# Filler matmuls on the Tensor engine in the routing phase and before the first expert group

A Trainium2 kernel in raw Bass, reviewed for correctness before it was run.

## The reference

~~~python
import math
import jax, jax.numpy as jnp
from jax import lax
import numpy as np
D_MODEL = 1024
BATCH = 1
SEQ = 256
DEPTH = 2
N_A_LAYERS = DEPTH // 2
N_B_LAYERS = DEPTH - N_A_LAYERS
HG_HEADS = 8
HG_DK = D_MODEL // HG_HEADS
HG_DV = D_MODEL // HG_HEADS
HG_KEY = HG_HEADS * HG_DK
HG_VAL = HG_HEADS * HG_DV
HG_CHUNK = 64
ATT_HEADS = 8
ATT_HD = D_MODEL // ATT_HEADS
ATT_SCALE = ATT_HD ** -0.5
MOBA_BLOCK = 256
MOBA_TOPK = 3
Q_CHUNK = 16
NUM_BUCKETS = 32
MAX_DISTANCE = 1024
N_GROUPS = 4
EXPERTS_PER_GROUP = 8
N_EXPERTS = N_GROUPS * EXPERTS_PER_GROUP
EXPERT_TOPK = 2
EXPERT_FF = D_MODEL // 2
ROW_BLOCK = 128
EPS = 1e-6
kernel_name = 'hgrn2_moba_yoco_hmoe'
def rms_norm(x, w):
    xf = x.astype(jnp.float32)
    y = xf * lax.rsqrt(jnp.mean(xf * xf, axis=-1, keepdims=True) + EPS)
    return (y * w.astype(jnp.float32)).astype(x.dtype)
def _to_chunks(t, n_heads):
    b, l, _ = t.shape
    return t.reshape(b, l // HG_CHUNK, HG_CHUNK, n_heads, -1).transpose(1, 0, 3, 2, 4)
def _gla_chunk_step(state, inp):
    q, k, v, log_f = inp
    b = jnp.cumsum(log_f, axis=2)
    causal = jnp.tril(jnp.ones((HG_CHUNK, HG_CHUNK), dtype=bool))[:, :, None]
    diff = b[:, :, :, None, :] - b[:, :, None, :, :]
    decay = jnp.where(causal, jnp.exp(jnp.where(causal, diff, 0.0)), 0.0)
    scores = jnp.einsum('bhtsd,bhsd->bhts', q[:, :, :, None, :] * decay, k)
    o = (jnp.einsum('bhts,bhsv->bhtv', scores, v)
         + jnp.einsum('bhtd,bhdv->bhtv', q * jnp.exp(b), state))
    b_last = b[:, :, -1, :]
    k_dec = k * jnp.exp(b_last[:, :, None, :] - b)
    state = jnp.exp(b_last)[..., None] * state + jnp.einsum('bhsd,bhsv->bhdv', k_dec, v)
    return state, o
def hgrn2_mixer(h, w_in, lower_bound, o_norm, w_out):
    bsz, seqlen, _ = h.shape
    proj = h @ w_in
    q, f_logit, i, g = jnp.split(proj, [HG_KEY, 2 * HG_KEY, 2 * HG_KEY + HG_VAL], axis=-1)
    lb = lower_bound.astype(jnp.float32)
    f = lb + (1.0 - lb) * jax.nn.sigmoid(f_logit.astype(jnp.float32))
    log_f = jnp.log(f)
    k = 1.0 - f
    qs = _to_chunks(q.astype(jnp.float32) * HG_DK ** -0.5, HG_HEADS)
    ks = _to_chunks(k, HG_HEADS)
    vs = _to_chunks(i.astype(jnp.float32), HG_HEADS)
    gs = _to_chunks(log_f, HG_HEADS)
    state0 = jnp.zeros((bsz, HG_HEADS, HG_DK, HG_DV), jnp.float32)
    _, o = lax.scan(_gla_chunk_step, state0, (qs, ks, vs, gs))
    o = o.transpose(1, 0, 3, 2, 4).reshape(bsz, seqlen, HG_HEADS, HG_DV)
    gate = jax.nn.silu(g.astype(jnp.float32).reshape(bsz, seqlen, HG_HEADS, HG_DV))
    o = rms_norm(o, o_norm) * gate
    return o.reshape(bsz, seqlen, HG_VAL).astype(h.dtype) @ w_out
def shared_kv(mem, kv_norm, w_kv, k_norm):
    bsz, seqlen, _ = mem.shape
    n_blocks = -(-seqlen // MOBA_BLOCK)
    pad = n_blocks * MOBA_BLOCK - seqlen
    kv = rms_norm(mem, kv_norm) @ w_kv
    k, v = jnp.split(kv, 2, axis=-1)
    k = rms_norm(k.reshape(bsz, seqlen, ATT_HEADS, ATT_HD), k_norm)
    v = v.reshape(bsz, seqlen, ATT_HEADS, ATT_HD)
    def to_blocks(t):
        t = jnp.pad(t, ((0, 0), (0, pad), (0, 0), (0, 0)))
        return t.reshape(bsz, n_blocks, MOBA_BLOCK, ATT_HEADS, ATT_HD).transpose(0, 3, 1, 2, 4)
    k_blocks = to_blocks(k)
    v_blocks = to_blocks(v)
    k_mean = jnp.mean(k_blocks.astype(jnp.float32), axis=3).astype(k.dtype)
    return k_blocks, v_blocks, k_mean
def t5_bucket(dist):
    n = jnp.maximum(dist, 0)
    max_exact = NUM_BUCKETS // 2
    log_ratio = (jnp.log(jnp.maximum(n, max_exact).astype(jnp.float32) / max_exact)
                 / math.log(MAX_DISTANCE / max_exact))
    large = max_exact + (log_ratio * (NUM_BUCKETS - max_exact)).astype(jnp.int32)
    large = jnp.minimum(large, NUM_BUCKETS - 1)
    return jnp.where(n < max_exact, n, large)
def moba_mixer(h, w_q, q_norm, w_o, k_blocks, v_blocks, k_mean, rel_bias):
    bsz, seqlen, _ = h.shape
    n_blocks = k_blocks.shape[2]
    topk = min(MOBA_TOPK, n_blocks)
    q = rms_norm((h @ w_q).reshape(bsz, seqlen, ATT_HEADS, ATT_HD), q_norm)
    q = q.transpose(0, 2, 1, 3)
    bias_tab = rel_bias.astype(jnp.float32)
    b_ix = jnp.arange(bsz)[:, None, None, None]
    h_ix = jnp.arange(ATT_HEADS)[None, :, None, None]
    key_off = jnp.arange(MOBA_BLOCK)
    def attend(c):
        start = c * Q_CHUNK
        blk = start // MOBA_BLOCK
        q_c = lax.dynamic_slice_in_dim(q, start, Q_CHUNK, axis=2)
        q_pos = start + jnp.arange(Q_CHUNK)
        gate = jnp.einsum('bhqd,bhnd->bhqn', q_c, k_mean, preferred_element_type=jnp.float32)
        gate = jnp.where(jnp.arange(n_blocks) < blk, gate, -jnp.inf)
        _, sel = lax.top_k(gate, topk)
        valid = jnp.arange(topk) < blk
        k_sel = k_blocks[b_ix, h_ix, sel]
        v_sel = v_blocks[b_ix, h_ix, sel]
        s_sel = jnp.einsum('bhqd,bhqnkd->bhqnk', q_c, k_sel,
                           preferred_element_type=jnp.float32) * ATT_SCALE
        dist_sel = q_pos[None, None, :, None, None] - (sel[..., None] * MOBA_BLOCK + key_off)
        s_sel = s_sel + bias_tab[t5_bucket(dist_sel), h_ix[..., None]]
        s_sel = jnp.where(valid[:, None], s_sel, -jnp.inf)
        k_own = lax.dynamic_index_in_dim(k_blocks, blk, axis=2, keepdims=False)
        v_own = lax.dynamic_index_in_dim(v_blocks, blk, axis=2, keepdims=False)
        s_own = jnp.einsum('bhqd,bhkd->bhqk', q_c, k_own,
                           preferred_element_type=jnp.float32) * ATT_SCALE
        dist_own = q_pos[:, None] - (blk * MOBA_BLOCK + key_off)[None, :]
        s_own = s_own + bias_tab[t5_bucket(dist_own)].transpose(2, 0, 1)
        s_own = jnp.where(dist_own >= 0, s_own, -jnp.inf)
        logits = jnp.concatenate([s_sel.reshape(bsz, ATT_HEADS, Q_CHUNK, topk * MOBA_BLOCK), s_own], axis=-1)
        p = jax.nn.softmax(logits, axis=-1).astype(v_blocks.dtype)
        p_sel = p[..., :topk * MOBA_BLOCK].reshape(bsz, ATT_HEADS, Q_CHUNK, topk, MOBA_BLOCK)
        p_own = p[..., topk * MOBA_BLOCK:]
        return (jnp.einsum('bhqnk,bhqnkd->bhqd', p_sel, v_sel)
                + jnp.einsum('bhqk,bhkd->bhqd', p_own, v_own))
    o = lax.map(attend, jnp.arange(seqlen // Q_CHUNK))
    o = o.transpose(1, 0, 3, 2, 4).reshape(bsz, seqlen, ATT_HEADS * ATT_HD)
    return o @ w_o
def hier_moe(h, w_group, b_group, w_expert, b_expert, w_in, w_out):
    bsz, seqlen, d = h.shape
    ht = h.reshape(-1, d)
    n_tok = ht.shape[0]
    g_logits = (ht @ w_group).astype(jnp.float32) + b_group.astype(jnp.float32)
    g_prob = jax.nn.softmax(g_logits, axis=-1)
    g_idx = jnp.argmax(g_logits, axis=-1)
    g_w = jnp.take_along_axis(g_prob, g_idx[:, None], axis=1)
    e_logits = ((ht @ w_expert).astype(jnp.float32) + b_expert.astype(jnp.float32)).reshape(
        n_tok, N_GROUPS, EXPERTS_PER_GROUP)
    e_logits = jnp.take_along_axis(e_logits, g_idx[:, None, None], axis=1)[:, 0]
    top_p, top_i = lax.top_k(jax.nn.softmax(e_logits, axis=-1), EXPERT_TOPK)
    weights = g_w * (top_p / jnp.sum(top_p, axis=-1, keepdims=True))
    expert_id = (g_idx[:, None] * EXPERTS_PER_GROUP + top_i).astype(jnp.int32)
    flat_id = expert_id.reshape(-1)
    flat_w = weights.reshape(-1)
    n_assign = flat_id.shape[0]
    order = jnp.argsort(flat_id)
    sorted_id = flat_id[order]
    token_of = order // EXPERT_TOPK
    counts = jnp.bincount(flat_id, length=N_EXPERTS).astype(jnp.int32)
    padded = (counts + ROW_BLOCK - 1) // ROW_BLOCK * ROW_BLOCK
    seg_start = jnp.cumsum(counts) - counts
    pad_end = jnp.cumsum(padded)
    pad_start = pad_end - padded
    dest = pad_start[sorted_id] + jnp.arange(n_assign, dtype=jnp.int32) - seg_start[sorted_id]
    n_rb = -(-n_assign // ROW_BLOCK) + N_EXPERTS
    cap = n_rb * ROW_BLOCK
    row_token = jnp.zeros((cap,), jnp.int32).at[dest].set(token_of.astype(jnp.int32))
    x_buf = ht[row_token].reshape(n_rb, ROW_BLOCK, d)
    block_expert = jnp.minimum(
        jnp.searchsorted(pad_end, jnp.arange(n_rb, dtype=jnp.int32) * ROW_BLOCK, side='right'),
        N_EXPERTS - 1)
    def expert_block(args):
        xb, e = args
        hu = xb @ w_in[e]
        return (jax.nn.silu(hu[:, :EXPERT_FF]) * hu[:, EXPERT_FF:]) @ w_out[e]
    y_buf = lax.map(expert_block, (x_buf, block_expert)).reshape(cap, d)
    y = y_buf[dest] * flat_w[order][:, None].astype(y_buf.dtype)
    out = jnp.zeros_like(ht).at[token_of].add(y)
    return out.reshape(bsz, seqlen, d)
def setup_inputs(seed: int = 0) -> dict:
    key = jax.random.key(seed)
    ks = jax.random.split(key, 24)
    def nrm(k, shape, scale):
        return jax.random.normal(k, shape, jnp.float32) * scale
    res = (2.0 * DEPTH) ** -0.5
    return {
        'x': nrm(ks[0], (BATCH, SEQ, D_MODEL), 1.0),
        'mix_norm': 1.0 + nrm(ks[1], (DEPTH, D_MODEL), 0.05),
        'ffn_norm': 1.0 + nrm(ks[2], (DEPTH, D_MODEL), 0.05),
        'hg_w_in': nrm(ks[3], (N_A_LAYERS, D_MODEL, 2 * HG_KEY + 2 * HG_VAL), D_MODEL ** -0.5),
        'hg_lb': nrm(ks[4], (N_A_LAYERS + 1, HG_KEY), 0.5),
        'hg_o_norm': 1.0 + nrm(ks[5], (N_A_LAYERS, HG_DV), 0.05),
        'hg_w_out': nrm(ks[6], (N_A_LAYERS, HG_VAL, D_MODEL), HG_VAL ** -0.5 * res),
        'kv_norm': 1.0 + nrm(ks[7], (D_MODEL,), 0.05),
        'w_kv': nrm(ks[8], (D_MODEL, 2 * ATT_HEADS * ATT_HD), D_MODEL ** -0.5),
        'k_norm': 1.0 + nrm(ks[9], (ATT_HD,), 0.05),
        'att_w_q': nrm(ks[10], (N_B_LAYERS, D_MODEL, ATT_HEADS * ATT_HD), D_MODEL ** -0.5),
        'q_norm': 1.0 + nrm(ks[11], (N_B_LAYERS, ATT_HD), 0.05),
        'att_w_o': nrm(ks[12], (N_B_LAYERS, ATT_HEADS * ATT_HD, D_MODEL), (ATT_HEADS * ATT_HD) ** -0.5 * res),
        'rel_bias': nrm(ks[13], (NUM_BUCKETS, ATT_HEADS), 0.5),
        'moe_w_group': nrm(ks[14], (DEPTH, D_MODEL, N_GROUPS), D_MODEL ** -0.5),
        'moe_b_group': nrm(ks[15], (DEPTH, N_GROUPS), 0.01),
        'moe_w_expert': nrm(ks[16], (DEPTH, D_MODEL, N_EXPERTS), D_MODEL ** -0.5),
        'moe_b_expert': nrm(ks[17], (DEPTH, N_EXPERTS), 0.01),
        'moe_w_in': nrm(ks[18], (DEPTH, N_EXPERTS, D_MODEL, 2 * EXPERT_FF), D_MODEL ** -0.5),
        'moe_w_out': nrm(ks[19], (DEPTH, N_EXPERTS, EXPERT_FF, D_MODEL), EXPERT_FF ** -0.5 * res),
    }
def reference(x, mix_norm, ffn_norm, hg_w_in, hg_lb, hg_o_norm, hg_w_out, kv_norm, w_kv, k_norm,
              att_w_q, q_norm, att_w_o, rel_bias, moe_w_group, moe_b_group, moe_w_expert,
              moe_b_expert, moe_w_in, moe_w_out):
    lower_bounds = jnp.cumsum(jax.nn.softmax(hg_lb.astype(jnp.float32), axis=0), axis=0)
    k_blocks = v_blocks = k_mean = None
    for layer in range(DEPTH):
        hmix = rms_norm(x, mix_norm[layer])
        if layer < N_A_LAYERS:
            x = x + hgrn2_mixer(hmix, hg_w_in[layer], lower_bounds[layer], hg_o_norm[layer], hg_w_out[layer])
        else:
            j = layer - N_A_LAYERS
            x = x + moba_mixer(hmix, att_w_q[j], q_norm[j], att_w_o[j], k_blocks, v_blocks, k_mean, rel_bias)
        x = x + hier_moe(rms_norm(x, ffn_norm[layer]), moe_w_group[layer], moe_b_group[layer],
                         moe_w_expert[layer], moe_b_expert[layer], moe_w_in[layer], moe_w_out[layer])
        if layer == N_A_LAYERS - 1:
            k_blocks, v_blocks, k_mean = shared_kv(x, kv_norm, w_kv, k_norm)
    return x
_drawn_inputs = setup_inputs
def setup_inputs(seed=0):
    import zlib
    import numpy as np
    out = dict(_drawn_inputs(seed))
    spreads = {}
    factors = {'kv_norm': 4.582,
     'k_norm': 8.0,
     'q_norm': 5.829,
     'moe_b_group': 6.703,
     'moe_b_expert': 5.332}
    for name, (base, spread) in spreads.items():
        noise = np.random.default_rng([zlib.crc32(name.encode()), seed]).standard_normal(out[name].shape)
        drawn = base * np.exp(spread * noise) if base else spread * noise
        out[name] = __import__('jax').numpy.asarray(drawn.astype(out[name].dtype))
    for name, factor in factors.items():
        out[name] = (out[name] * factor).astype(out[name].dtype)
    return out
~~~

## The kernel before

This version passed the check below.

Parts that the change does not touch are left out, as marked.

~~~python
import concourse.bass as bass
from concourse import mybir
from contextlib import ExitStack
FP32 = mybir.dt.float32
I32 = mybir.dt.int32
U8 = mybir.dt.uint8
ALU = mybir.AluOpType
ACT = mybir.ActivationFunctionType
AX = mybir.AxisListType
P = 128
T = 256
TT = T // P
D = 1024
KD = D // P
H = 8
LEVELS = 7
NG, EG = 4, 8
E = NG * EG
FF = 512
KF = FF // P
EPS = 1e-6
QSCALE = float(P) ** -0.5
VG = [(1, 0), (0, 0), (1, 1), (0, 1), (1, 2), (1, 3), (0, 2), (0, 3)]
BLK = 32
CAP = 32
GRP = P // BLK
QUADS = E // GRP
QC = 3 * GRP
EXTRAS = 2
RING = 8
UN = 2
ITERS = QUADS // UN
TURNS = QC * UN // RING
MAXPASS = T // CAP
# ... lines 35 to 37 left out
MOE = [MOE0, MOE1]
NR = 3 * P
XR = 16
FIRST = P + 7 * KD + 2 * H
SMALL = P + BLK + E
LATE = SMALL + 204 + 2 * KD * (NG + E)
(POW_MIX0, _, POW_O, _, _, _, POW_FFN0, _, POW_MIX1, _, POW_K, POW_Q, POW_FFN1, _) = range(1, 15)
def build(nc, x, hg_w_in, hg_w_out, w_kv, att_w_q, att_w_o, rel_bias, moe_w_in, moe_w_out, c_first, c_late, c_masks, c_bucket, c_future, out):
    with ExitStack() as ctx:
        def sb(name, shape, dt=FP32):
            return ctx.enter_context(nc.sbuf_tensor(name, shape, dt))
        def sem(name):
            return ctx.enter_context(nc.semaphore(name))
        ctx.enter_context(nc.allow_non_contiguous_dma(reason="small vectors spread over partitions"))
        ps = ctx.enter_context(nc.psum_tensor("ps", [P, 8, 512], FP32))
        bias_dram = nc.dram_tensor("bias_scratch", (H, P * (NR + 1)), FP32, kind="Internal").ap()
# ... lines 54 to 56 left out
        late = sb("late", [P, LATE])
        ident = first[:, 0:P]
        before = late[:, 0:P]
        ones = sb("ones", [P, P])
        masks = sb("masks", [P, LEVELS + 1, P], U8)
        slot = late[:, P:P + BLK]
# ... lines 63 to 361 left out
        def _(pool):
            pool.memset(ones[:], 1.0).then_inc(setup, 1)
            pool.memset(mhalf[:], -0.5).then_inc(setup, 1)
            pool.wait_ge(setup, 2)
# ... lines 366 to 396 left out
        def _(act):
            def transposed(n, a, bank, dsts):
                act.wait_ge(nt_done, 2 * n + 2)
                ts = slice(a * P, (a + 1) * P)
                for dst, w in dsts:
                    src = ps[:, bank + 1, :].rearrange("p (k t) -> p k t", t=P)
                    for j in range(4):
                        i = act.activation(dst[:, 4 + j, ts], src[:, j, :], ACT.Copy, scale=wcol[:, w, 4 + j:5 + j])
# ... lines 405 to 441 left out
            for a in range(TT):
                oT_tile(a, a, oT)
            def weighted_columns(layer, buf, half, bank):
                for k in range(4):
                    i = act.activation(xgT[:, buf, 4 * half + k, :], ps[:, bank, k * P:(k + 1) * P], ACT.Copy,
                                       scale=wrow[:, layer, 4 * half + k:4 * half + k + 1])
                return i
# ... lines 449 to 554 left out
        def _(dve):
# ... lines 556 to 563 left out
            def rms(i, c0, c1, width, meanwhile=lambda: None):
                mean_ready(c0, c1, width)
                meanwhile()
                dve.wait_ge(rstd_ready, i)
            def transposed(n, a, bank, dsts):
                dve.wait_ge(nt_done, 2 * n + 1)
                ts = slice(a * P, (a + 1) * P)
                for dst, w in dsts:
                    src = ps[:, bank, :].rearrange("p (k t) -> p k t", t=P)
                    dve.tensor_tensor(dst[:, 0:4, ts], src, wcol[:, w, 0:4].unsqueeze(2).to_broadcast([P, 4, P]),
                                      ALU.mult).then_inc(hT_dve, 1)
# ... lines 575 to 816 left out
                        dve.wait_ge(down_done, it * (2 * UN) + 2 * q)
                    dve.tensor_copy(hidT, ps[:, 5, :].rearrange("p (k s) -> p k s", s=P)).then_inc(hidT_ready, 1)
                def spread_out(it, u):
                    q = P0 + u
                    dve.wait_ge(st_done, it * UN + (q + 1))
                    if not (type(it) is int and it * UN + q < 1):
                        dve.wait_ge(c_done, it * (4 * UN) + 4 * q)
                    dve.tensor_copy(spread, ps[:, 4, 0:T]).then_inc(s_ready, 1)
                def pick_for(it, u):
                    q = P0 + u
                    if not (type(it) is int and it * UN + q < 1):
                        dve.wait_ge(gat_done, it * (2 * UN) + 2 * q)
                    if not (type(it) is int and it * UN + q < 1):
                        dve.wait_ge(pickw_ready, it * UN + q)
                    build_pick(pos, it * UN + u, pick_ready)
                def weigh(it, u):
                    q = P0 + u
                    dve.wait_ge(pick_ready, it * UN + (q + 1))
                    if not (type(it) is int and it * UN + q < 1):
                        dve.wait_ge(st_done, it * UN + q)
                    dve.tensor_tensor(pickw, pick, wgt[:, it * UN + u].unsqueeze(3).to_broadcast([P, TT, GRP, BLK]),
                                      ALU.mult).then_inc(pickw_ready, 1)
                gate_weights(layer)
                passes(layer)
                def body(it):
                    for u in range(UN):
                        last = last_quad(it, u)
                        weigh(it, u)
                        if not last:
                            pick_for(it, u + 1)
                        silu(it, u)
                        spread_out(it, u)
                over_quads(dve, body, lambda: over(layer))
                for i in range(4):
                    dve.wait_ge(c_done, 4 * (P0 + QUADS) - 3 + i)
                    dst = xs[:, i // 2, (i % 2) * 512:(i % 2 + 1) * 512]
                    dve.tensor_tensor(dst, dst, ps[:, i, :], ALU.add).then_inc(moe_added, 1)
            moe(0)
            for dst, w, n in ((hkvT, 1, 4), (hqT, 2, 4)):
                for a in range(TT):
                    transposed(n + a, a, 4 + 2 * a, [(dst, w)])
                    if w == 1 and a == 1:
                        dve.wait_ge(moe_added, 4)
                        for b in range(TT):
                            link(dve.tensor_tensor_reduce(out=xn[:, b, :], in0=xs[:, b, :], in1=xs[:, b, :], scale=1.0,
                                                          scalar=0.0, op0=ALU.mult, op1=ALU.add,
                                                          accum_out=ms[:, XR + b:XR + b + 1]))
                            mean_ready(XR + b, XR + b + 1, D)
            dve.wait_ge(rstd_ready, POW_MIX1 + 1)
            def head_norm(i0, dst, i):
                for j in range(4):
                    half, a = j // 2, j % 2
                    dve.wait_ge(sq_done, i0 + j + 1)
                    link(dve.tensor_reduce(ms[:, a * H + half * 4:a * H + half * 4 + 4],
                                           dst[:, a, half * 512:(half + 1) * 512]
                                           .rearrange("p (h n) -> p h n", n=P), AX.X, ALU.add))
                rms(i, 0, TT * H, P)
                for a in range(TT):
                    j = dve.tensor_scalar(rstd[:, a * H:(a + 1) * H], rstd[:, a * H:(a + 1) * H],
                                          rstd[:, XR + a:XR + a + 1], None, ALU.mult)
                link(j)
                for a in range(TT):
                    dve.tensor_tensor(dst[:, a, :].rearrange("p (h n) -> p h n", n=P),
                                      ps[:, i0 + 2 * a:i0 + 2 * a + 2, :].rearrange("p b (h n) -> p (b h) n", n=P),
                                      rstd[:, a * H:(a + 1) * H].unsqueeze(2).to_broadcast([P, H, P]),
                                      ALU.mult).then_inc(kqn_ready, 1)
            head_norm(0, kn, POW_K)
            head_norm(4, qn, POW_Q)
            dve.wait_ge(biasload, 16)
            for h in range(H + 1):
                if h < H:
                    bank = 4 + h % 4
                    dve.wait_ge(sc_done, h + 1)
                    dve.tensor_tensor(prob[:, h, 0:P], ps[:, bank, 0:P], bias[:, h, P:T], ALU.add)
                    link(dve.tensor_tensor(prob[:, h, P:NR], ps[:, bank, P:NR], bias[:, h, :], ALU.add))
                    dve.tensor_reduce(nmax[:, h, 0:1], prob[:, h, 0:P], AX.X, ALU.max, negate=True)
                    dve.tensor_reduce(nmax[:, h, 1:2], prob[:, h, P:NR], AX.X, ALU.max, negate=True)\
                       .then_inc(mx_ready, 1)
                if h >= 1:
                    dve.wait_ge(ex_done, h)
                    link(dve.reciprocal(einv[:, h - 1, :], esum[:, h - 1, :]))
                    dve.tensor_scalar(prob[:, h - 1, 0:P], prob[:, h - 1, 0:P], einv[:, h - 1, 0:1], None, ALU.mult)
                    dve.tensor_scalar(prob[:, h - 1, P:NR], prob[:, h - 1, P:NR], einv[:, h - 1, 1:2], None,
                                      ALU.mult).then_inc(pn_ready, 1)
            projected_and_routed(1, POW_FFN1)
            moe(1)
        @block.tensor
        def _(pe):
            def mm(o, l, r, start=True, stop=True):
                return pe.matmul(o, l, r, start=start, stop=stop)
            def tr(o, i):
                return pe.transpose(o, i, ident)
            def arrived(c, it=0):
                pe.wait_ge(loaded[c % RING], it * (16 * TURNS) + 16 * (c // RING + 1))
            def transposes(n, a, bank, src, half_in=lambda half: None):
                for k in range(KD):
                    if k % 4 == 0:
                        half_in(k // 4)
                    i = tr(ps[:, bank + k // 4, (k % 4) * P:(k % 4 + 1) * P], src[:, a, k * P:(k + 1) * P])
                    if k % 4 == 3:
                        i.then_inc(nt_done, 1)
            def hT_ready(n):
                pe.wait_ge(hT_dve, n)
                pe.wait_ge(hT_act, n)
            def project(c, lhs, bank, a, signal):
                arrived(c)
                for k in range(KD):
                    i = mm(ps[:, bank, :], lhs[:, k, a * P:(a + 1) * P], up_view(c)[:, k, :], k == 0, k == KD - 1)
                i.then_inc(signal, 1)
            def project_rows(c, j, lhs, bank, a, half):
                arrived(c)
                for k in range(KD // 2):
                    i = mm(ps[:, bank, :], lhs[:, j * (KD // 2) + k, a * P:(a + 1) * P],
                           rows_view(chunk(c))[:, k, half * 512:(half + 1) * 512],
                           j == 0 and k == 0, j == 1 and k == KD // 2 - 1)
                return i
            pe.wait_ge(first_in, 16)
            for a in range(TT):
                pe.wait_ge(xn_ready, a + 1)
                transposes(a, a, 4 + 2 * a, xn)
            hT_ready(2)
            for j, (signal, bank0) in enumerate(((f_done, 0), (q_done, 4))):
                for hp in range(4):
                    c = MIX0 + 2 * j + hp // 2
                    if j == 0 and hp == 0:
                        pe.wait_ge(part_in, 16)
                    else:
                        arrived(c)
                    if j == 1 and hp == 3:
                        pe.wait_ge(rb_ready, 1)
                    for h in (2 * hp, 2 * hp + 1):
                        for k in range(KD):
                            i = mm(ps[:, bank0 + hp, (h % 2) * T:(h % 2 + 1) * T],
                                   up_view(c)[:, k, (h % 4) * P:(h % 4 + 1) * P], hT[:, k, :], k == 0, k == KD - 1)
                    i.then_inc(signal, 1)
                    if j == 0 and hp == 1:
                        pe.wait_ge(rb_in, 16 * 3)
                        mm(ps[0:H, 7, 0:NR], rbw, bucket).then_inc(rb_done, 1)
            q3 = qp_all.rearrange("p (h t) -> p h t", t=T)
            k3 = ks_all.rearrange("p (h t) -> p h t", t=T)
            pe.wait_ge(k_ready, 4)
            pe.wait_ge(q_ready, 4)
            for l in range(LEVELS + 1):
                if l:
                    pe.wait_ge(upd_ready, l)
                    pe.wait_ge(pred_done, l)
                def asked(v):
                    return v if l == 0 else v.rearrange("p (n two m) -> p n two m", two=2, m=1 << (l - 1))[:, :, 1, :]
                for h in range(H):
                    for a in range(TT):
                        b = 2 * h + a
                        i = mm(asked(ps[:, b // 4, (b % 4) * P:(b % 4 + 1) * P]), k3[:, h, a * P:(a + 1) * P],
                               asked(q3[:, h, a * P:(a + 1) * P]))
                i.then_inc(lev_done, 1)
                kind, i = VG[l]
                if l >= 4:
                    pe.wait_ge(gate_ready if VG[l - 4][0] else v_ready, VG[l - 4][1] + 1)
                project(MIX0 + 4 + 2 * (i // 2) + (1 - kind), hT, 4 + l % 4, i % 2, vg_done)
            pe.wait_ge(upd_ready, LEVELS + 1)
            pe.wait_ge(pred_done, LEVELS + 1)
            pe.wait_ge(v_ready, 4)
            pe.wait_ge(gate_ready, 4)
            for a in range(TT):
                if a:
                    for h in range(H):
                        i = mm(ps[:, h // 4, (h % 4) * P:(h % 4 + 1) * P], k3[:, h, 0:P], q3[:, h, P:T])
                    i.then_inc(lev_done, 1)
                    pe.wait_ge(cross_ready, 1)
                for h in range(H):
                    o = ps[:, 4 + 2 * a + h // 4, (h % 4) * P:(h % 4 + 1) * P]
                    if a:
                        mm(o, scross[:, h, :], v_all[:, 0, h * P:(h + 1) * P], True, False)
                    i = mm(o, sdiag[:, 2 * h + a, :], v_all[:, a, h * P:(h + 1) * P], a == 0, True)
                    if h % 4 == 3:
                        i.then_inc(o_done, 1)
            def out_and_router(layer, n, c, lhs):
                for a in range(TT):
                    if layer == 0:
                        if a:
                            pe.wait_ge(oT_ready, 2)
                        for k in range(KD):
                            if k % 4 == 0:
                                pe.wait_ge(og_ready, 2 * a + k // 4 + 1)
                            i = tr(ps[:, 2 * a + k // 4, (k % 4) * P:(k % 4 + 1) * P], og[:, a, k * P:(k + 1) * P])
                            if k % 4 == 3:
                                i.then_inc(ot_done, 1)
                    for j in range(2):
                        pe.wait_ge(oT_ready, 6 + 2 * j if layer else 2 * a + j + 1)
                        for half in range(2):
                            i = project_rows(c + j, j, lhs, 4 + 2 * a + half, a, half)
                            if j:
                                i.then_inc(pr_done, 1)
                            if a and j and half == 0:
                                router(layer, 0)
                        if a and j == 0:
                            pe.wait_ge(x_added, 4 * layer + 2)
                            transposes(n, 0, 0, xs)
                pe.wait_ge(asg_ready, 2 * layer + 1)
                pe.wait_ge(x_added, 4 * layer + 3)
                mm(ps[:, 6, 0:E], before, asg[:, 0, :]).then_inc(pos_done, 1)
                pe.wait_ge(x_added, 4 * layer + 4)
                transposes(n + 1, 1, 2, xs)
                mm(ps[:, 7, 0:E], ones[:], asg[:, 0, :], True, False)
                router(layer, 1)
            def router(layer, a):
                for k in range(KD):
                    if k == 0:
                        pe.wait_ge(hT_dve, (3, 9)[layer] + a)
                    if k == KD // 2:
                        pe.wait_ge(hT_act, (3, 9)[layer] + a)
                    i = mm(ps[:, a, 0:NG + E], hrT[:, k, a * P:(a + 1) * P], wr[:, layer, k, :], k == 0, k == KD - 1)
                i.then_inc(rt_done, 1)
            out_and_router(0, 2, MIX0 + 8, oT)
            def gather(q, bank, half, signal):
                for k in range(4):
                    for a in range(TT):
                        i = mm(ps[:, bank, k * P:(k + 1) * P], hn[:, a, (4 * half + k) * P:(4 * half + k + 1) * P],
                               pick[:, a].rearrange("p e s -> p (e s)"), a == 0, a == TT - 1)
                if signal is not None:
                    i.then_inc(signal, 1)
                return i
            def up(weights, half, buf, gate_up, ks):
                for k in ks:
                    for x in range(GRP):
                        rows = slice(x * BLK, (x + 1) * BLK)
                        i = mm(ps[rows, 6 + gate_up, :], xgT[:, buf, 4 * half + k, rows],
                               rows_view(weights[x])[:, k, gate_up * 512:(gate_up + 1) * 512],
                               half == 0 and k == 0, half == 1 and k == KD // 2 - 1)
                return i
            def hidden_T(bank, signal):
                for k in range(KF):
                    i = tr(ps[:, bank, k * P:(k + 1) * P], hid[:, k * P:(k + 1) * P])
                i.then_inc(signal, 1)
            def down(weights, half, ks):
                for k in ks:
                    for x in range(GRP):
                        rows = slice(x * BLK, (x + 1) * BLK)
                        i = mm(ps[rows, 6 + half, :], hidT[:, k, rows],
                               down_view(weights[x])[:, k, half * 512:(half + 1) * 512], k == 0, k == KF - 1)
                return i
            def spread_T(bank, signal):
                for a in range(TT):
                    i = tr(ps[:, bank, a * P:(a + 1) * P], pickw[:, a].rearrange("p e s -> p (e s)"))
                if signal is not None:
                    i.then_inc(signal, 1)
            def over(layer):
                s = ov[layer]
                pe.wait_ge(nblk_ready, layer + 1)
                n = pe.value_load(nblk[0:1, layer:layer + 1], min_val=1, max_val=MAXPASS)
                with pe.If(n > 1):
                    with pe.Fori(1, n) as b:
                        with pe.Fori(0, QUADS) as q:
                            v = b * QUADS + q - (QUADS - 1)
                            pe.wait_ge(s["pick"], v)
                            gather(q, 4, 0, None)
                            gather(q, 5, 1, s["gat"])
                            pe.wait_ge(s["xg"], v)
                            spread_T(4, s["st"])
                            pe.wait_ge(s["w"], v * (16 * 2 * GRP))
                            for half in range(2):
                                w = [chunk(GRP * half + x) for x in range(GRP)]
                                for gate_up in range(2):
                                    i = up(w, half, 1, gate_up, range(KD // 2))
                            i.then_inc(s["up"], 1)
                            pe.wait_ge(s["hid"], v)
                            hidden_T(5, s["ht"])
                            pe.wait_ge(s["hidT"], v)
                            pe.wait_ge(s["wd"], v * (16 * GRP))
                            for half in range(2):
                                i = down([chunk(x) for x in range(GRP)], half, range(KF))
                            i.then_inc(s["y"], 1)
                            pe.wait_ge(s["ye"], v)
                            pe.wait_ge(s["sp"], v)
                            for a in range(TT):
                                for half in range(2):
                                    i = mm(ps[:, 2 * a + half, :], spread[:, a * P:(a + 1) * P],
                                           y[:, half * 512:(half + 1) * 512], False, False)
                            i.then_inc(s["c"], 1)
                    pe.wait_ge(s["end"], 1)
            def moe(layer):
                P0 = layer * QUADS
                def gather_for(it, u):
                    q = P0 + u
                    pe.wait_ge(pick_ready, it * UN + (q + 1))
                    fresh = type(it) is int and it * UN + q < 2
                    if not fresh:
                        pe.wait_ge(s_ready, it * UN + q - 1)
                    gather(None, 4, 0, gat_done)
                    if not fresh:
                        pe.wait_ge(hidT_ready, it * UN + q - 1)
                    gather(None, 5, 1, gat_done)
                def first_half(a):
                    for k in range(4):
                        i = mm(ps[:, 2 + k, 0:P], hn[:, a, k * P:(k + 1) * P], pick[:, a].rearrange("p e s -> p (e s)"),
                               a == 0, a == TT - 1)
                    return i
                def second_half(ks):
                    for k in ks:
                        for a in range(TT):
                            i = mm(ps[:, 1, k * P:(k + 1) * P], hn[:, a, (4 + k) * P:(5 + k) * P],
                                   pick[:, a].rearrange("p e s -> p (e s)"), a == 0, a == TT - 1)
                    return i
                pe.wait_ge(xn_ready, (3, 5)[layer])
                pe.wait_ge(first_pick, layer + 1)
                first_half(0)
                pe.wait_ge(asg_ready, 2 * layer + 2)
                mm(ps[:, 7, 0:E], before, asg[:, 1, :], False, True).then_inc(pos_done, 1)
                pe.wait_ge(xn_ready, (4, 6)[layer])
                pe.wait_ge(pick_ready, P0 + 1)
                first_half(1).then_inc(gat_done, 1)
                second_half(range(2))
                def combine(it, u, start, stop):
                    q = P0 + u
                    pe.wait_ge(s_ready, it * UN + (q + 1))
                    if start:
                        pe.wait_ge(nblk_ready, layer + 1)
                    for a in range(TT):
                        for half in range(2):
                            if a == 0:
                                pe.wait_ge(y_ready, it * (2 * UN) + (2 * q + 1 + half))
                            i = mm(ps[:, 2 * a + half, :], spread[:, a * P:(a + 1) * P],
                                   y[:, half * 512:(half + 1) * 512], start, stop).then_inc(c_done, 1)
                def body(it):
                    for u in range(UN):
                        last = last_quad(it, u)
                        q = P0 + u
                        n0 = type(it) is int and it * UN + q < 1
                        def group_in(r):
                            for x in range(GRP):
                                if in_extra(r + x, it):
                                    pe.wait_ge(extra_in[r + x - RING], 16 * (layer + 1))
                                else:
                                    if freed(r + x, it):
                                        pe.wait_ge(first_part_in, 16 * GRP * (layer + 1))
                                    arrived(ring_chunk(layer, r + x, it), it)
                        def group(r):
                            return [home(layer, r + x, it) for x in range(GRP)]
                        r = QC * u
                        group_in(r)
                        first = is_int(it, 0) and u == 0
                        if first:
                            pe.wait_ge(first_rows, layer + 1)
                            for k in range(KD // 2):
                                for gate_up in range(2):
                                    if k == 0 and not n0:
                                        pe.wait_ge(y_ready, 2 * q - 1 + gate_up)
                                    i = up(group(r), 0, 0, gate_up, [k])
                                if k == 0:
                                    i.then_inc(first_k_done, 1)
                            i.then_inc(rows_done, 1)
                            second_half(range(2, 4)).then_inc(gat_done, 1)
                            mm(ps[:, 0, 0:E], ones[:], asg[:, 0, :], True, False)
                            mm(ps[:, 0, 0:E], ones[:], asg[:, 1, :], False, True).then_inc(count_done, 1)
                        else:
                            pe.wait_ge(xg_ready, it * (2 * UN) + (2 * q + 2))
                            for gate_up in range(2):
                                pe.wait_ge(y_ready, it * (2 * UN) + (2 * q - 1 + gate_up))
                                i = up(group(r), 0, u % 2, gate_up, range(KD // 2))
                            i.then_inc(rows_done, 1)
                        if not last:
                            gather_for(it, u + 1)
                        r += GRP
                        if last:
                            pe.wait_ge(up_part_in, 16 * GRP * (layer + 1))
                            up(group(r), 1, u % 2, 0, range(KD // 4))
                            up(group(r), 1, u % 2, 1, range(KD // 4))
                        group_in(r)
                        if first:
                            pe.wait_ge(xg_ready, 2 * q + 2)
                        for gate_up in range(2):
                            up(group(r), 1, u % 2, gate_up, range(KD // 4 if last else 0, KD // 2)).then_inc(up_done, 1)
                        if not last:
                            pe.wait_ge(xg_ready, it * (2 * UN) + (2 * q + 4))
                        pe.wait_ge(hid_ready, it * UN + (q + 1))
                        hidden_T(5, ht_done)
                        pe.wait_ge(pickw_ready, it * UN + (q + 1))
                        if not n0:
                            pe.wait_ge(s_ready, it * UN + q)
                        spread_T(4, st_done)
                        pe.wait_ge(hidT_ready, it * UN + (q + 1))
                        r += GRP
                        if last:
                            for k in range(KF - 1):
                                pe.wait_ge(down_part_in[k], 16 * GRP * (layer + 1))
                                for half in range(2):
                                    down(group(r), half, [k])
                        group_in(r)
                        for half in range(2):
                            down(group(r), half, [KF - 1] if last else range(KF)).then_inc(down_done, 1)
                        combine(it, u, is_int(it, 0) and u == 0, last)
                over_quads(pe, body, lambda: over(layer))
            moe(0)
            for a in range(TT):
                transposes(4 + a, a, 4 + 2 * a, xs, lambda half: pe.wait_ge(moe_added, 2 * a + half + 1))
            for a in range(TT):
                hT_ready(5 + a)
                for half in range(2):
                    project_rows(MIX1, 0, hkvT, 2 * a + half, a, half)
            for i in range(4):
                project_rows(MIX1 + 1, 1, hkvT, 2 * (i % 2) + i // 2, i % 2, i // 2).then_inc(kq_done, 1)
            hT_ready(8)
            for i in range(4):
                project_rows(MIX1 + 2, 0, hqT, 4 + 2 * (i % 2) + i // 2, i % 2, i // 2)
            for i in range(4):
                project_rows(MIX1 + 3, 1, hqT, 4 + 2 * (i % 2) + i // 2, i % 2, i // 2).then_inc(kq_done, 1)
            def heads_transposes(src, bank0, n0):
                for a in range(TT):
                    pe.wait_ge(kqn_ready, n0 + a + 1)
                    if a == 0:
                        pe.wait_ge(kqn_ready, n0 + 2)
                    for h in range(H):
                        i = tr(ps[:, bank0 + h // 2, (h % 2) * T + a * P:(h % 2) * T + (a + 1) * P],
                               src[:, a, h * P:(h + 1) * P])
                        if a and h % 2:
                            i.then_inc(tkq_done, 1)
            def att_v(part):
                j, half = part // 2, part % 2
                if j == 0:
                    pe.wait_ge(kqT_ready, 2 * half + 2)
                for a in range(TT):
                    i = project_rows(MIX1 + 4 + j, j, hkvT, 2 * half + a, a, half)
                    if j:
                        i.then_inc(av_done, 1)
            def scores(h):
                if h >= 4:
                    pe.wait_ge(mx_ready, h - 3)
                bank = 4 + h % 4
                mm(ps[:, bank, 0:P], qT[:, h, 0:P], kT[:, h, 0:P])
                mm(ps[:, bank, P:NR], qT[:, h, P:T], kT[:, h, :]).then_inc(sc_done, 1)
            def probs_T(h):
                pe.wait_ge(pn_ready, h + 1)
                if h < 4:
                    pe.wait_ge(mx_ready, h + 5)
                else:
                    pe.wait_ge(pT_ready, h - 3)
                for j in range(3):
                    i = tr(ps[:, 4 + h % 4, j * P:(j + 1) * P], prob[:, h, j * P:(j + 1) * P])
                i.then_inc(pt_done, 1)
            def probs_v(b):
                pe.wait_ge(pT_ready, 2 * b + 2)
                for h in (2 * b, 2 * b + 1):
                    o = (h % 2) * T
                    mm(ps[:, b, o:o + T], v_all[:, 0, h * P:(h + 1) * P], probT[:, h, 0:T], True, False)
                    i = mm(ps[:, b, o + P:o + T], v_all[:, 1, h * P:(h + 1) * P], probT[:, h, T:NR], False, True)
                i.then_inc(pv_done, 1)
            heads_transposes(kn, 0, 0)
            att_v(0)
            heads_transposes(qn, 4, 2)
            att_v(1)
            pe.wait_ge(kqT_ready, 8)
            for h in range(4):
                scores(h)
            att_v(2)
            for h in range(4, H):
                scores(h)
            att_v(3)
            for h in range(4):
                probs_T(h)
            pe.wait_ge(av_ready, 4)
            for b in range(4):
                probs_v(b)
                if b < 2:
                    probs_T(4 + 2 * b)
                    probs_T(5 + 2 * b)
            out_and_router(1, 6, MIX1 + 6, oT)
            moe(1)
_INS = ['x', 'hg_w_in', 'hg_w_out', 'w_kv', 'att_w_q', 'att_w_o', 'rel_bias', 'moe_w_in', 'moe_w_out']
def constants(v):
    import math
    import numpy as np
    i = np.arange(P)
    masks = np.zeros((P, LEVELS + 1, P), np.uint8)
    masks[i, 0, i] = 1
    for l in range(1, LEVELS + 1):
        m = 1 << (l - 1)
        masks[:, l, :] = ((i[:, None] // (2 * m) == i[None, :] // (2 * m)) & (i[:, None] // m % 2 == 0)
                          & (i[None, :] // m % 2 == 1))
    places = 1 + np.arange(BLK, dtype=np.float32)
    dist = T - 1 - np.arange(NR)
    n = np.maximum(dist, 0)
    ratio = np.log(np.maximum(n, 16).astype(np.float32) / np.float32(16)) / np.float32(math.log(1024 / 16))
    buckets = np.where(n < 16, n, np.minimum(16 + (ratio * np.float32(16)).astype(np.int32), 31))
    def spread(a):
# ... lines 1300 to 1320 left out
def kernel(**inputs):
# ... lines 1322 to 1326 left out
    def give(name, a):
        arrays[name] = a
        args.append(nc.dram_tensor(name, a.shape, mybir.dt.from_np(a.dtype), kind="ExternalInput").ap())
# ... lines 1330 to 1333 left out
    args.append(nc.dram_tensor("out_0", (1, T, D), FP32, kind="ExternalOutput").ap())
# ... lines 1335 to 1338 left out
~~~

## The change

The change keeps the Tensor engine active through the short waits of the routing phase, so that its clock stays at the high rate for the expert matmuls that follow. A helper `keep_busy(n, bank)` issues `n` matmuls of the resident `ones` and `ident` operands into the last 128 columns of a PSUM bank, where no result is kept. It is called between the position matmuls, the transposes and the router of each layer, and again around the first expert gather. No result is taken from the filler output, and the existing semaphores are unchanged.

~~~diff
--- before.py
+++ after.py
@@ -988,8 +988,11 @@
                         mm(o, scross[:, h, :], v_all[:, 0, h * P:(h + 1) * P], True, False)
                     i = mm(o, sdiag[:, 2 * h + a, :], v_all[:, a, h * P:(h + 1) * P], a == 0, True)
                     if h % 4 == 3:
                         i.then_inc(o_done, 1)
+            def keep_busy(n, bank):
+                for i in range(n):
+                    mm(ps[:, bank, 384:512], ones[:], ident)
             def out_and_router(layer, n, c, lhs):
                 for a in range(TT):
                     if layer == 0:
                         if a:
@@ -1013,11 +1016,13 @@
                             transposes(n, 0, 0, xs)
                 pe.wait_ge(asg_ready, 2 * layer + 1)
                 pe.wait_ge(x_added, 4 * layer + 3)
                 mm(ps[:, 6, 0:E], before, asg[:, 0, :]).then_inc(pos_done, 1)
+                keep_busy(2, 6)
                 pe.wait_ge(x_added, 4 * layer + 4)
                 transposes(n + 1, 1, 2, xs)
                 mm(ps[:, 7, 0:E], ones[:], asg[:, 0, :], True, False)
+                keep_busy(1, 6)
                 router(layer, 1)
             def router(layer, a):
                 for k in range(KD):
                     if k == 0:
@@ -1118,10 +1123,12 @@
                     return i
                 pe.wait_ge(xn_ready, (3, 5)[layer])
                 pe.wait_ge(first_pick, layer + 1)
                 first_half(0)
+                keep_busy(5, 6)
                 pe.wait_ge(asg_ready, 2 * layer + 2)
                 mm(ps[:, 7, 0:E], before, asg[:, 1, :], False, True).then_inc(pos_done, 1)
+                keep_busy(3, 6)
                 pe.wait_ge(xn_ready, (4, 6)[layer])
                 pe.wait_ge(pick_ready, P0 + 1)
                 first_half(1).then_inc(gat_done, 1)
                 second_half(range(2))
~~~

## The check

The check is the build for the chip, then a run in the instruction-level simulator with its race detector on. The run must end, and the outputs must be finite and agree with the reference within bounds. The ways it can end:

A. it passes
B. a data race: two accesses to the same memory (SBUF, PSUM or DRAM) that nothing orders, a PSUM bank conflict among them
C. a semaphore race: a wait that different increments can meet, or an increment or clear that is not ordered with a wait and can change what the wait sees
D. deadlock or hang: instructions wait on each other for ever, whether the build finds the cycle, the simulator stops, or the run times out
E. NaN or inf turns up in an output or on the way
F. wrong values: finite, but they differ from the reference by more than the check allows
G. a read of memory that was never written or still holds another tile's data, or an access out of bounds
H. the build refuses the kernel: no space, an operand or instruction that the hardware rules do not allow, or a check of the builder such as low-precision accumulation
I. the chip stops the program with an error

## The review, before the run

**What the filler touches.** Each call writes `ps[:, bank, 384:512]`, and all four calls pass bank 6. The filler reads only `ones` and `ident`, and it increments and waits on nothing. Counts of `pos_done`, `nt_done`, `rt_done` and `gat_done` are therefore the same as before, and no new deadlock or semaphore race can arise.

**Operands.** `ident` is `first[:, 0:P]`, and PE waits on `first_in` at its start. `ones` is set by the Pool engine before its `setup` wait. The old code already used it as a stationary operand a few instructions later, `mm(ps[:, 7, 0:E], ones[:], asg[:, 0, :], True, False)`. Shapes are 128x128 times 128x128 in fp32, and the output is 512 bytes per partition inside one bank. The build should accept this.

**Earlier contents of bank 6.** The second token tile's first projected half sits there (`4 + 2 * a + half` with a=1, half=0). `pe.wait_ge(x_added, 4 * layer + 3)` comes before the first filler, so that read is over.

**Written bits.** The filler uses start=True and clears the bits of bank 6 only. The position group there is one matmul with start and stop, so it is complete and its data stays. The open groups in this window, in bank 7 (`True, False`, then `False, True`) and in banks 2 to 5 (`first_half`), are not touched. `up` later opens bank 6 with start=True for each 32-row group, so filler values cannot leak into a sum.

**Calls after `first_pick`.** `keep_busy(5, 6)` follows `pe.wait_ge(first_pick, layer + 1)`. The first pick is built from the positions of tile 0, so the read of bank 6 should be finished by then. `keep_busy(3, 6)` follows the second position matmul, whose result lies in bank 7. Both look safe. The next writer of bank 6 is `up`, on the same engine and in order.

**Calls before `first_pick`: the doubtful place.** The sequence is `mm(ps[:, 6, 0:E], before, asg[:, 0, :]).then_inc(pos_done, 1)` followed at once by `keep_busy(2, 6)`. The increment releases a reader of `ps[:, 6, 0:32]`. That reader is in the omitted lines, but it must be the Vector or Scalar engine, because GpSimd cannot read PSUM.

PE waits for nothing between the increment and the two fillers. At 128 moving columns each is at least about 55 ns warm or 107 ns cold, so they can be writing bank 6 when the read begins. `pos_done` orders the read only after the position matmul.

The reader might instead run after the second `transposed`, whose `nt_done` follows the first two fillers. Even then `keep_busy(1, 6)` remains. It comes after the transposes and before `router(layer, 1)`, and PE has not yet waited on `first_pick`. Only a reader that waits for the second `rt_done` would be ordered behind every early filler. The separate `first_pick` signal, consumed before `asg_ready` reaches `2 * layer + 2`, suggests that the tile 0 positions are read earlier.

The columns 0:32 and 384:512 are disjoint, so no value is corrupted at the byte level. The Trainium skill's page on PSUM says that disjoint columns do not help. Two engines on the same bank and 32-partition quadrant collide, and the guard must go by bank. Filler and reader both span all four quadrants.

The surrounding code keeps this rule in the places visible here. Tile 0 and tile 1 positions use banks 6 and 7, counts use bank 0, and `transposed` splits DVE and ACT by bank. Bank 4 or 5 would have been free for the early calls, since `x_added` had passed two.

**Remaining doubt.** If the detector compares byte ranges only, or the hidden reader is ordered after the early fillers, the version passes with unchanged values.

The least trusted place is `keep_busy(2, 6)` straight after the `pos_done` increment, together with `keep_busy(1, 6)`.

Chances: A 0.24, B 0.70, C 0.01, D 0.01, E 0.005, F 0.015, G 0.01, H 0.01, I 0.00.

Forecast: B

## The result

The version failed with a data race.

~~~text
PsumBankConflict: PSUM bank conflict (core 0): DVE READ(ps) and the earlier PE WRITE(ps) both use PSUM bank 6, partitions 0-31, and nothing orders them: the earlier instruction is PE instruction #446 and engine DVE is only synchronized with PE instructions through #434. Two engines may not access one 2048-byte PSUM bank within the same 32-partition quadrant at the same time, reads included and whether or not their bytes overlap (here partitions 0-127 on PE and 0-127 on DVE): the bank is one single-ported RAM per partition and the hardware does not arbitrate. On trn2 the NEFF runs to completion and NRT reports TRAINIUM_NC_ERROR_TYPE_PSUM_COLLISION (NRT_EXEC_COMPLETED_WITH_ERR, code 1004), a colliding read can return corrupted data and a colliding Activation or DVE write is mostly dropped; measured for every pairing of a PE write, an Activation read or write and a DVE read or write in one block, clean across quadrants and across banks. Order the two with a semaphore wait, or put them on different banks. (neuron-cc's scheduler fences such pairs, in a pass concourse does not run; Tile serializes the accesses to each PSUM bank.)
Prior Instruction I-3193 :  PE Matmult out=[dt.float32@ps_set+3456:[[4096, 128], [1, 128]]] in=[dt.float32@first_set:[[200, 128], [1, 128]], dt.float32@ones_set:[[128, 128], [1, 128]]] start_tensor_calc=True stop_tensor_calc=True tile_size=(128, 128) tile_position=(0, 0) 
Current Instruction I-1825 : DVE TensorScalarPtr wait:S[positions_done]>=1 out=[dt.float32@work_set+10688:[[16384, 128], [8, 8], [1, 4]]] in=[dt.float32@ps_set+3072:[[4096, 128], [1, 32]], 1, dt.float32@work_set+5376:[[16384, 128], [1, 32]]] op0=AluOpType.add reverse0=False op1=AluOpType.mult reverse1=False apply_transpose=False is_tensor_scalar_addr=False is_scalar_tensor_tensor=True is_tensor_tensor_scan=False negate_second_output=False  update:S[dve_step]++1
~~~

## The repair

A later version passed the same check. Against the failing version:

~~~diff
--- before.py
+++ after.py
@@ -1011,23 +1011,23 @@
                                 i.then_inc(pr_done, 1)
                             if a and j and half == 0:
                                 router(layer, 0)
                         if a and j == 0:
                             pe.wait_ge(x_added, 4 * layer + 2)
                             transposes(n, 0, 0, xs)
                 pe.wait_ge(asg_ready, 2 * layer + 1)
                 pe.wait_ge(x_added, 4 * layer + 3)
                 mm(ps[:, 6, 0:E], before, asg[:, 0, :]).then_inc(pos_done, 1)
-                keep_busy(2, 6)
+                keep_busy(3, 4)
                 pe.wait_ge(x_added, 4 * layer + 4)
                 transposes(n + 1, 1, 2, xs)
                 mm(ps[:, 7, 0:E], ones[:], asg[:, 0, :], True, False)
-                keep_busy(1, 6)
+                keep_busy(1, 4)
                 router(layer, 1)
             def router(layer, a):
                 for k in range(KD):
                     if k == 0:
                         pe.wait_ge(hT_dve, (3, 9)[layer] + a)
                     if k == KD // 2:
                         pe.wait_ge(hT_act, (3, 9)[layer] + a)
                     i = mm(ps[:, a, 0:NG + E], hrT[:, k, a * P:(a + 1) * P], wr[:, layer, k, :], k == 0, k == KD - 1)
                 i.then_inc(rt_done, 1)
@@ -1118,22 +1118,22 @@
                 def second_half(ks):
                     for k in ks:
                         for a in range(TT):
                             i = mm(ps[:, 1, k * P:(k + 1) * P], hn[:, a, (4 + k) * P:(5 + k) * P],
                                    pick[:, a].rearrange("p e s -> p (e s)"), a == 0, a == TT - 1)
                     return i
                 pe.wait_ge(xn_ready, (3, 5)[layer])
                 pe.wait_ge(first_pick, layer + 1)
                 first_half(0)
-                keep_busy(5, 6)
+                keep_busy(7, 6)
                 pe.wait_ge(asg_ready, 2 * layer + 2)
                 mm(ps[:, 7, 0:E], before, asg[:, 1, :], False, True).then_inc(pos_done, 1)
-                keep_busy(3, 6)
+                keep_busy(4, 6)
                 pe.wait_ge(xn_ready, (4, 6)[layer])
                 pe.wait_ge(pick_ready, P0 + 1)
                 first_half(1).then_inc(gat_done, 1)
                 second_half(range(2))
                 def combine(it, u, start, stop):
                     q = P0 + u
                     pe.wait_ge(s_ready, it * UN + (q + 1))
                     if start:
                         pe.wait_ge(nblk_ready, layer + 1)
@@ -1201,18 +1201,19 @@
                             pe.wait_ge(s_ready, it * UN + q)
                         spread_T(4, st_done)
                         pe.wait_ge(hidT_ready, it * UN + (q + 1))
                         r += GRP
                         if last:
                             for k in range(KF - 1):
                                 pe.wait_ge(down_part_in[k], 16 * GRP * (layer + 1))
                                 for half in range(2):
                                     down(group(r), half, [k])
+                                keep_busy(12, 5)
                         group_in(r)
                         for half in range(2):
                             down(group(r), half, [KF - 1] if last else range(KF)).then_inc(down_done, 1)
                         combine(it, u, is_int(it, 0) and u == 0, last)
                 over_quads(pe, body, lambda: over(layer))
             moe(0)
             for a in range(TT):
                 transposes(4 + a, a, 4 + 2 * a, xs, lambda half: pe.wait_ge(moe_added, 2 * a + half + 1))
             for a in range(TT):
~~~

## Which parts matter

Each of these was run through the same check:

- the repair without its part at lines 1127 to 1130 (from `keep_busy(5, 6)`) of the failing version: passed the check
- the repair without its part at lines 1210 to 1210 (from `group_in(r)`) of the failing version: passed the check
- only the part of the repair at lines 1020 to 1020 (from `keep_busy(2, 6)`) of the failing version: failed with a data race, as before
- only the part of the repair at lines 1024 to 1024 (from `keep_busy(1, 6)`) of the failing version: failed with a data race, as before
- only the part of the repair at lines 1127 to 1130 (from `keep_busy(5, 6)`) of the failing version: failed with a data race, as before
- only the part of the repair at lines 1210 to 1210 (from `group_in(r)`) of the failing version: failed with a data race, as before

## Why

The fault is the choice of bank 6 in the two fillers issued before PE waits on `first_pick`: `keep_busy(2, 6)` and `keep_busy(1, 6)`.

PE issues `mm(ps[:, 6, 0:E], before, asg[:, 0, :]).then_inc(pos_done, 1)`. That increment releases a Vector engine read of the positions. The fillers write the same bank after it, and no wait on PE says that the read has finished.

The message matches this. A partition of `ps` holds 8 x 512 = 4096 elements, so bank 6 starts at element 3072. The DVE input is `ps_set+3072` with 32 columns, which is `ps[:, 6, 0:E]`. The PE output is `ps_set+3456`, which is 3072 + 384, with `ones_set` and `first_set` as inputs: a filler. The read carries `wait:S[positions_done]>=1`. One is reached at the first position matmul of layer 0, taking that semaphore to be `pos_done`, whose declaration is not printed.

DVE is synchronized through PE #434 and the conflicting write is #446. If #434 is the position matmul and waits are folded into instructions, as the printed DVE instruction shows its own wait, the numbers run as follows:

- #435 and #436 are `keep_busy(2, 6)`;
- #437 to #444 are the eight transposes of `transposes(n + 1, 1, 2, xs)`;
- #445 is the `ones` matmul into bank 7;
- #446 is `keep_busy(1, 6)`.

On that count the reported pair is the later filler against the read. The filler came earlier in the simulated order. The detector objects because nothing orders the two, not because they were seen to overlap. Columns 384:512 and 0:32 are disjoint, but the rule is per bank and quadrant, and both accesses span partitions 0-127.

**The repair.** Two parts remove the fault: `keep_busy(2, 6)` becomes `keep_busy(3, 4)`, and `keep_busy(1, 6)` becomes `keep_busy(1, 4)`. Each alone still fails with a data race, because the other filler stays in bank 6. The run in which only `keep_busy(1, 6)` was moved also shows that `keep_busy(2, 6)` is at fault, although the message does not name it.

This is a cure. Bank 4 last held the first projected half of tile 0, and PE has passed `pe.wait_ge(x_added, 4 * layer + 2)` by then. Its next use in the printed code is `first_half`, on PE itself and in order. The reader behind `x_added` is not printed; the passing runs support that it is done.

The part at lines 1127 to 1130 only changes 5 to 7 and 3 to 4, still in bank 6. The repair passes without it, so the fillers in bank 6 after `pe.wait_ge(first_pick, layer + 1)` raise no race. The part at line 1210 adds `keep_busy(12, 5)` elsewhere, and the repair passes without it too.

**Not settled.** The two bank changes with neither of the other parts were not run, nor with the count kept at 2 in place of 3. That this pair is enough follows from the runs together with the code, but no single run shows it.

## On a chip

Yes, if the filler and the read use the bank at the same time: the Trainium skill's page on PSUM states that a TensorE write and a VectorE read in one bank and quadrant raise `PSUM_COLLISION`, even at disjoint columns, and that the read can return wrong data, here wrong slot positions. The run still ends, with status 1004. How often the two would overlap on a chip is not shown by anything above; the run shows only that no wait prevents it.

## The review in hindsight

The review was right. The deciding step was: "PE waits for nothing between the increment and the two fillers", followed by applying the bank rule instead of comparing columns 0:32 with 384:512. It did not need the omitted reader. It inferred from GpSimd's lack of PSUM access that another engine reads the positions, and from `first_pick` that the read comes early.

It also followed the second call through, saying that `keep_busy(1, 6)` remains even if the reader waits for the second `transposed`. By the count of PE instructions, that call is the one the tool reported. It separated these two calls from the ones after `first_pick`, which the passing runs confirm, and it named bank 4 or 5 as free for the early calls; the repair used bank 4.

The fillers' duration, at least about 55 or 107 ns, shows that an overlap is possible on a chip, but the forecast did not need it. The detector asked only for an ordering, and in the simulated order the filler came before the read.

## What to carry to other kernels

A matmul whose result nobody reads is still a PSUM write, so its bank needs the same proof as any other: each access of that bank and quadrant by another engine, before or after the filler, must be ordered against it. Compare accesses by bank and 32-partition quadrant, not by columns. A matmul that signals its reader hands the bank over at that increment; where the reader waits for nothing later from PE, PE may not touch the bank again until it has waited on something that follows the read. Check each inserted call against the waits before it; here the same bank passed the check after `first_pick` and raced before it.
